# A change to a kernel

A Trainium2 kernel in raw Bass. Each change is traced through the code before it is run; then its result is given, and at the end why.

## The inputs

From the reference program:

~~~python
D_MODEL = 1024
BATCH = 1
SEQ = 512
DEPTH = 2
HEAD_DIM = 64
N_HEADS_A = 6
DILATED_PATTERNS = ((128, 1), (512, 4), (2048, 16))
N_HEADS_B = 6
Q_LORA_RANK = 384
KV_LORA_RANK = 256
QK_NOPE_DIM = 64
QK_ROPE_DIM = 32
V_HEAD_DIM = 64
ROPE_BASE = 10000.0
MLA_Q_BLOCK = 128
N_HEADS_C = 4
GRID_W = 64
NA_ROWS = 8
NA_COLS = 16
NA_COL_BLOCK = 16
NA_COL_SPAN = 32
WIDTH_A = N_HEADS_A * HEAD_DIM
WIDTH_B = N_HEADS_B * V_HEAD_DIM
WIDTH_C = N_HEADS_C * HEAD_DIM
MIX_WIDTH = WIDTH_A + WIDTH_B + WIDTH_C
SPLIT_SIZES = (WIDTH_A, WIDTH_A, WIDTH_A, Q_LORA_RANK, KV_LORA_RANK, QK_ROPE_DIM, WIDTH_C, WIDTH_C, WIDTH_C)
IN_COLS = sum(SPLIT_SIZES)
D_FF = 2816
N_EXPERTS = 8
TOP_K = 2
D_FF_EXPERT = 3584
MOE_BLOCK = 128
RMS_EPS = 1e-6
NEG_INF = -1e30
kernel_name = "hybrid_dilated_mla_neighbourhood_moe_encoder"
_drawn_inputs = setup_inputs
def setup_inputs(seed: int = 0) -> dict:
    key = jax.random.key(seed)
    ks = jax.random.split(key, 24)
    f32 = jnp.float32
    n_dense = (DEPTH + 1) // 2
    n_moe = DEPTH // 2
    res = (2 * DEPTH) ** -0.5
    def normal(k, shape, fan_in, gain=1.0):
        return jax.random.normal(k, shape, f32) * (gain * fan_in ** -0.5)
    def norm_gain(k, shape):
        return 1.0 + 0.02 * jax.random.normal(k, shape, f32)
    return {
        "x": jax.random.normal(ks[0], (BATCH, SEQ, D_MODEL), f32),
        "g_mix": norm_gain(ks[1], (DEPTH, D_MODEL)),
        "w_in": normal(ks[2], (DEPTH, D_MODEL, IN_COLS), D_MODEL),
        "g_q": norm_gain(ks[3], (DEPTH, Q_LORA_RANK)),
        "g_kv": norm_gain(ks[4], (DEPTH, KV_LORA_RANK)),
        "w_uq": normal(ks[5], (DEPTH, Q_LORA_RANK, N_HEADS_B * (QK_NOPE_DIM + QK_ROPE_DIM)), Q_LORA_RANK),
        "w_ukv": normal(ks[6], (DEPTH, KV_LORA_RANK, N_HEADS_B * (QK_NOPE_DIM + V_HEAD_DIM)), KV_LORA_RANK),
        "rpb": 0.1 * jax.random.normal(ks[7], (DEPTH, N_HEADS_C, 2 * NA_ROWS - 1, 2 * NA_COLS - 1), f32),
        "g_out_a": norm_gain(ks[8], (DEPTH, WIDTH_A)),
        "g_out_b": norm_gain(ks[9], (DEPTH, WIDTH_B)),
        "g_out_c": norm_gain(ks[10], (DEPTH, WIDTH_C)),
        "w_o": normal(ks[11], (DEPTH, MIX_WIDTH, D_MODEL), MIX_WIDTH, res),
        "g_ffn": norm_gain(ks[12], (DEPTH, D_MODEL)),
        "w1": normal(ks[13], (n_dense, D_MODEL, D_FF), D_MODEL),
        "w3": normal(ks[14], (n_dense, D_MODEL, D_FF), D_MODEL),
        "w2": normal(ks[15], (n_dense, D_FF, D_MODEL), D_FF, res),
        "w_router": normal(ks[16], (n_moe, D_MODEL, N_EXPERTS), D_MODEL),
        "e_w1": normal(ks[17], (n_moe, N_EXPERTS, D_MODEL, D_FF_EXPERT), D_MODEL),
        "e_w3": normal(ks[18], (n_moe, N_EXPERTS, D_MODEL, D_FF_EXPERT), D_MODEL),
        "e_w2": normal(ks[19], (n_moe, N_EXPERTS, D_FF_EXPERT, D_MODEL), D_FF_EXPERT, res),
        "g_final": norm_gain(ks[20], (D_MODEL,)),
    }
def setup_inputs(seed=0):
    import zlib
    import numpy as np
    out = dict(_drawn_inputs(seed))
    spreads = {}
    factors = {'g_q': 5.59,
     'g_kv': 3.313,
     'g_out_a': 4.992,
     'g_out_b': 4.04,
     'g_out_c': 5.026,
     'g_ffn': 3.173,
     'g_final': 2.965}
    for name, (base, spread) in spreads.items():
        noise = np.random.default_rng([zlib.crc32(name.encode()), seed]).standard_normal(out[name].shape)
        drawn = base * np.exp(spread * noise) if base else spread * noise
        out[name] = __import__('jax').numpy.asarray(drawn.astype(out[name].dtype))
    for name, factor in factors.items():
        out[name] = (out[name] * factor).astype(out[name].dtype)
    return out
~~~

## The kernel

This version passes the check below. Parts that the changes do not touch are left out, as marked.

~~~python
from contextlib import ExitStack
import concourse.bass as bass
from concourse import mybir
F32 = mybir.dt.float32
F32R = mybir.dt.float32r
U32 = mybir.dt.uint32
I32 = mybir.dt.int32
ALU = mybir.AluOpType
ACT = mybir.ActivationFunctionType
AX = mybir.AxisListType
P = 128
SEQ, D, LAYERS = 512, 1024, 2
NT = SEQ // P
ND = D // P
HD = 64
HA, HB, HC = 6, 6, 4
NH = HA + HB + HC
RQ, RKV, ROPE = 384, 256, 32
QKB = HD + ROPE
WA, WB, WC = HA * HD, HB * HD, HC * HD
IN_COLS = 3 * WA + RQ + RKV + ROPE + 3 * WC
COL_QA, COL_KA, COL_VA = 0, WA, 2 * WA
COL_B = 3 * WA
COL_QC = COL_B + RQ + RKV + ROPE
COL_KC, COL_VC = COL_QC + WC, COL_QC + 2 * WC
DB = RQ + RKV + ROPE
DFF = 2816
NE, DFE = 8, 3584
GRID, NAR, NAC = 64, 8, 16
EPS = 1e-6
NEG = -1e30
STRIP = 2 * SEQ - P
UNIT = 2 * P
NU = (2 * SEQ) // UNIT + NE - 1
PADW = 128
RING = 6144
T_ID = 0
T_EPS = T_ID + P
T_COS = T_EPS + 1
T_SIN = T_COS + NT * HB * 16
T_DIST = T_SIN + NT * HB * 16
T_AMASK = T_DIST + STRIP
T_CMASK = T_AMASK + STRIP
T_TRI = T_CMASK + GRID
T_ONES = T_TRI + P
T_UNIT = T_ONES + P
T_E = T_UNIT + NU * NE
T_W = T_E + NE
PAIRS = [("A", 0), ("A", 1), ("A", 2), ("B", 0), ("B", 1), ("B", 2), ("C", 0), ("C", 1)]
STEPS = NH * NT
FT = DFF // P
FE = DFE // P
ARENA = 25472
ROWS = 2 * D
FC = 4
CHUNKS = FE // FC
SLOTS = 7
SLOT = ND * FC * P
PARTS = 3 * CHUNKS
EHS = 4
GIVEN_GU, GIVEN_FREE, GIVEN_Y, GIVEN_TURN = FE, 4, 4, 2
Y_TURNS = {2: (0, 1), 4: (2, 3)}
CLASSES = [128, 132, 136, 140, 144, 148, 152, 156, 160, 168, 176, 184, 192, 208, 224, 256]
HIGH = -(1 << 12)
WS = 3
VS = 3
GROUPS = [(0, WA), (WA, WA + WB), (WA + WB, D)]
CH = DFF // UNIT
SLOPES = [2.0 ** (-8.0 * (h + 1) / HA) for h in range(HA)]
QSCALE = {"A": HD ** -0.5, "B": QKB ** -0.5, "C": HD ** -0.5}
ROT = 6
def front_jobs():
    j = []
    for t in range(NT + 1):
        j += [(("hT", t, i), "AD"[i]) for i in range(2)] if t < NT else []
        j += [(("cb", t - 1, i), "AD"[i]) for i in range(2)] if t else []
    j += [(("v", t, i), "AD"[i]) for t in range(NT) for i in range(2)]
    j += [(("cT", t, i), "AD"[i]) for t in range(NT) for i in range(2)]
    j += [(("qn", t, i), "A") for t in range(NT) for i in range(2)]
    j += [(("kvn", t, i), "D") for t in range(NT) for i in range(2)]
    j += prep_jobs(0)
    j += [(("S", 0), "D"), (("S", 1), "D")]
    for g in range(STEPS):
        if g + 2 < STEPS:
            j.append((("S", g + 2), "X" if PAIRS[(g + 2) // 8][0] == "B" else "D"))
        j.append((("PT", g), "AD"[g % 2]))
        p, k = g // 8, g % 8
        if p + 1 < len(PAIRS):
            j += prep_at(p + 1, k)
    for t in range(NT + 1):
        j += [(("yT", t, i), "AD"[i]) for i in range(2)] if t < NT else []
        j += [(("op", t - 1, 0), "D")] if t else []
    return j
def second_norm_jobs(l):
    j = []
    for t in range(NT + 2):
        j += [(("op", t, 1), "D")] if t < NT else []
        j += [(("h2", t - 1, i), "AD"[i]) for i in range(2)] if 1 <= t <= NT else []
        j += [(("lg", t - 2), "D")] if t >= 2 and l == LAYERS - 1 else []
    return j
def prep_jobs(p):
    if PAIRS[p][0] == "B":
        return [(("qk", p, w, i), "Q") for i in range(2) for w in range(2)]
    return [(("qk", p, w), "Q") for w in (1, 0)]
def prep_at(p, k):
    js = prep_jobs(p)
    at = [1, 2, 3, 4] if len(js) == 4 else [1, 3]
    return [js[at.index(k)]] if k in at else []
HIGH_AT = {1: [(1, 0)], 2: [(1, 1)], 3: [(0, 0), (0, 1)]}
LOW_AT = {1: [(1, 0)], 2: [(1, 1)], 3: [(0, 0)], 4: [(0, 1)]}
def parts_at(p, k, table):
    if PAIRS[p][0] == "B":
        return [name[2:] for name, _ in prep_at(p, k)]
    return table.get(k, [])
def dense_jobs():
    j = [((m, f), "AD"[m == "u"]) for f in range(FT) for m in ("g", "u")]
    j += [(("d", i, t), "D") for i in range(2) for t in range(NT)]
    return j
def moe_front_jobs():
    return [(("lt",), "D"), (("rk",), "D")]
def split_order():
    order = [("w", 0), ("w", 1), ("x", 0), ("w", 2), ("x", 1), ("x", 2), ("x", 3)]
    order += [("w", j) for j in range(WS, 2 * FT)] + [("h", 0), ("v", 0), ("v", 1)]
    for f in range(1, FT):
        order += [("h", f), ("v", f + 1)]
    return order + [("v", n) for n in range(FT + 1, 2 * FT)]
SPLITS = split_order()
def split_of(kind, j):
    return SPLITS.index((kind, j))
# ... lines 130 to 143 left out
    def bank(self, *name):
        return self.at[name] % ROT
    def filled(self, *name):
        return self.at[name] + 1
    def emptied(self, *name):
        return self.nth[self.at[name]]
def trunk(nc, a):
    J = Jobs()
    ctx = ExitStack()
    with ctx:
        def sb(name, cols, dt=F32, rows=P):
            return ctx.enter_context(nc.sbuf_tensor(name, [rows, cols], dt))
        def sem(name):
            return ctx.enter_context(nc.semaphore(name))
        ps = ctx.enter_context(nc.psum_tensor("ps", [P, 8, 512], F32))
        x = sb("x_rows", NT * D)
        hT_at = nc.sbuf_base
        hT = sb("hT", ND * SEQ)
# ... lines 162 to 167 left out
        A0 = sb("attention_arena", ARENA)
        off = [0]
        def part(n):
            s = off[0]
            off[0] += n
            assert off[0] <= ARENA, off[0]
            return A0[:, s:s + n]
# ... lines 175 to 182 left out
        x3 = x[:, :].rearrange("p (t d) -> p t d", t=NT)
# ... lines 184 to 209 left out
        ident = tab[:, T_ID:T_ID + P]
# ... lines 211 to 241 left out
        yrow = A0[:, ROWS:2 * ROWS].rearrange("p (b d) -> p b d", b=2)
# ... lines 243 to 245 left out
        eh = A0[:, at:at + EHS * UNIT].rearrange("p (f s) -> p f s", f=EHS)
        at += EHS * UNIT
        esil = A0[:, at:at + 2 * UNIT].rearrange("p (b s) -> p b s", b=2)
        at += 2 * UNIT
        logitT = A0[0:NE, at:at + SEQ]
        assert at + SEQ <= ARENA and EHS == NT
        h4 = on
        hot = A0[:, at - 2 * UNIT - EHS * UNIT:at - 2 * UNIT].rearrange("p (t s) -> p t s", t=NT)
        XT = hT[:, 0:ND * UNIT].rearrange("p (k s) -> p k s", k=ND)
        back = A0[:, 0:8 * D].rearrange("p (n d) -> p n d", n=2 * NT)
        used = [0]
        def rt(*shape):
            n = 1
            for d in shape:
                n *= d
            v = gains[:, 2 * D + used[0]:2 * D + used[0] + n]
            used[0] += n
            return v.rearrange("p (a b) -> p a b", a=shape[0]) if len(shape) == 2 else v
        logit, top, lot0, lot1, both = (rt(NT, NE) for _ in range(5))
        pick = rt(NT * NE).bitcast(U32).rearrange("p (t e) -> p t e", t=NT)
        rank, hit = rt(NT, NE), rt(NT, NE)
        pickf, slotf = rt(NT, 2), rt(NT, 2)
        gap, eg, den, g0, g1 = (rt(NT) for _ in range(5))
        tile_cnt = rt(NT, NE)
        cnt, more, units, incl, excl, first, tot = (rt(NE) for _ in range(7))
        past, owns, left = rt(NU, NE), rt(NU, NE), rt(NU, NE)
        planf = rt(3 * NU + 2)
        hot_at = rt(NT)
        plan = rt(3 * NU + 2).bitcast(I32)
        slot = rt(NT * 2).bitcast(U32)
        wr = rt(ND * NE).rearrange("p (k e) -> p k e", k=ND)
        rows_dram = nc.dram_tensor("rows_by_slot", [(NU + 2) * UNIT, D], F32).ap()
        y_dram = nc.dram_tensor("results_by_slot", [(NU + 1) * UNIT, D], F32).ap()
        pad_dram = nc.dram_tensor("padded_bias", [GRID, LAYERS * HC * 15, PADW], F32).ap()
        loaded = [sem("ring_loaded_0"), sem("ring_loaded_1")]
        tab_in, gains_in = sem("tables_loaded"), sem("gains_loaded")
        x_in = [sem(f"x_loaded_{t}") for t in range(NT)]
        ident_in, mix_in = sem("identity_loaded"), sem("first_gain_loaded")
# ... lines 284 to 302 left out
        fin_ready, sums_ready = sem("final_rows_ready"), sem("final_sums_ready")
        filled_before, router_in = sem("rows_filled_before_scatter"), sem("router_loaded")
        gates_sub, gates_exp, lots_ready = sem("gate_gap_ready"), sem("gate_exp_done"), sem("lots_ready")
        slots_ready, plan_ready, scattered = sem("slots_ready"), sem("plan_ready"), sem("rows_scattered")
        rows_in, slot_in = sem("unit_rows_loaded"), [sem(f"slot_loaded_{i}") for i in range(SLOTS)]
        turned, turn_out = sem("unit_turns_filled"), sem("unit_turns_emptied")
        gu_filled, e_silu, gu_free = sem("gate_up_filled"), sem("expert_silu_done"), sem("gate_up_banks_given")
        dn_done, y_out, y_stored = sem("down_steps_done"), sem("unit_results_emptied"), sem("results_stored")
        w2_used = sem("slices_of_w2_used")
        gathered = [sem(f"results_gathered_{t}") for t in range(NT)]
        hot_ready = sem("places_in_first_unit_ready")
        final_gain, idle_set = sem("final_gain_loaded"), sem("idle_rows_set")
        entries = []
        def wsrc(ap, c0, n):
            return ap[:, c0:c0 + n].rearrange("(k p) c -> p k c", p=P)
        def entry(key, loads, last):
            entries.append((key, loads, last))
        for l in range(LAYERS):
            w_in, w_uq, w_ukv, w_o = (a[n][l] for n in ("w_in", "w_uq", "w_ukv", "w_o"))
            entry((l, "b"), [(0, 8, DB, wsrc(w_in, COL_B, DB))], (l, "cb", NT - 1, 1))
# ... lines 323 to 347 left out
        def wview(key, i=0):
            n = n_of[key]
            o, k, c, _ = entries[n][1][i]
            s = (n % 2) * RING + o
            return ring[:, s:s + k * c].rearrange("p (k c) -> p k c", k=k)
        def layer_gains(l):
            return [(g_mix, a["g_mix"][l]), (g_ffn, a["g_ffn"][l]),
                    (g_out[:, 0:WA], a["g_out_a"][l]), (g_out[:, WA:WA + WB], a["g_out_b"][l]),
                    (g_out[:, WA + WB:], a["g_out_c"][l]), (g_q, a["g_q"][l]), (g_kv, a["g_kv"][l])]
        NG = 7
        block = ctx.enter_context(nc.Block())
        def parts_free(engine, kind, j):
            if kind == "w" and j >= WS:
                engine.wait_ge(filled, J.filled(0, "gu"[(j - WS) % 2], (j - WS) // 2))
            elif kind == "v" and j < VS:
                engine.wait_ge(filled, J.filled(0, "u", FT - 2 if j < 2 else FT - 1))
            elif kind == "v" and j - VS == FT - 1:
                engine.wait_ge(filled, J.filled(0, "d", 0, NT - 1))
            elif kind == "v":
                engine.wait_ge(w2_used, j - VS + 1 - (j - VS >= FT))
        @block.sync
        def _(sp):
            sp.dma_start(x3[:, 0, :], a["x"][0, 0:P, :]).then_inc(x_in[0], 16)
            sp.dma_start(tab[:, 0:T_COS], a["tables"][:, 0:T_COS]).then_inc(ident_in, 16)
            sp.dma_start(g_mix, a["g_mix"][0].partition_broadcast(P)).then_inc(mix_in, 16)
            sp.dma_start(x3[:, 1, :], a["x"][0, P:2 * P, :]).then_inc(x_in[1], 16)
            for n, (key, loads, last) in enumerate(entries):
                if n >= 2:
                    last_use = entries[n - 2][2]
                    if last_use[0] == "split":
                        sp.wait_ge(low_made, split_of(*last_use[1:]) + 1)
                    else:
                        sp.wait_ge(filled, J.filled(*last_use))
                for (o, k, c, src) in loads:
                    s = (n % 2) * RING + o
                    sp.dma_start(ring[:, s:s + k * c].rearrange("p (k c) -> p k c", k=k), src)\
                        .then_inc(loaded[n % 2], 16)
                if n == 0:
                    for t in range(2, NT):
                        sp.dma_start(x3[:, t, :], a["x"][0, t * P:(t + 1) * P, :]).then_inc(x_in[t], 16)
                    sp.dma_start(tab[:, T_COS:], a["tables"][:, T_COS:]).then_inc(tab_in, 16)
            L = LAYERS - 1
            def load_part(e, p):
                c, m = divmod(p, 3)
                if m < 2:
                    src = a[("e_w1", "e_w3")[m]][0][e][:, c * FC * P:(c + 1) * FC * P].rearrange("(k p) c -> p k c", p=P)
                    sp.dma_start(gate_up[p % SLOTS], src).then_inc(slot_in[p % SLOTS], 16)
                else:
                    src = a["e_w2"][0][e][c * FC * P:(c + 1) * FC * P, :].rearrange("(f p) c -> p f c", p=P)
                    sp.dma_start(down[p % SLOTS], src).then_inc(slot_in[p % SLOTS], 16)
            def slot_used(u, p):
                c, m = divmod(p, 3)
                sp.wait_ge(dn_done if m == 2 else gu_filled, u * FE + (c * FC + FC + GIVEN_GU))
            sp.wait_ge(pv_done, LAYERS * STEPS)
            for p in range(SLOTS - 3):
                load_part(0, p)
            assert n_of[(L, "o", 0)] % 2 == 1
            sp.wait_ge(filled, J.filled(L, "op", NT - 1, 0))
            load_part(0, SLOTS - 3)
            sp.wait_ge(filled, J.filled(L, "op", NT - 1, 1))
            load_part(0, SLOTS - 2)
            load_part(0, SLOTS - 1)
            sp.wait_ge(plan_ready, 1)
            n_units = sp.value_load(plan[0:1, 2 * NU:2 * NU + 1], min_val=1, max_val=NU)
            with sp.Fori(0, NU) as u:
                with sp.If(u < n_units):
                    e = sp.value_load(plan[0:1, bass.ds(u, 1)], min_val=0, max_val=NE - 1)
                    nxt = sp.value_load(plan[0:1, bass.ds(u + 2 * NU + 1, 1)], min_val=0, max_val=NE - 1)
                    for p in range(SLOTS, PARTS):
                        slot_used(u, p - SLOTS)
                        load_part(e, p)
                    with sp.If(u + 1 < n_units):
                        for p in range(SLOTS):
                            slot_used(u, PARTS - SLOTS + p)
                            load_part(nxt, p)
                    sp.sem_inc(idle_set, 16)
                with sp.Else():
                    sp.dma_start(y_dram[bass.ds(u * UNIT + UNIT, UNIT), :], a["x"][0][0:UNIT, :]).then_inc(idle_set, 16)
            for t in range(NT):
                sp.wait_ge(fin_ready, t + 1)
                sp.dma_start(a["out"][0][t * P:(t + 1) * P, :], x3[:, t, :]).then_inc(out_done, 16)
            sp.wait_ge(out_done, 16 * NT)
        @block.gpsimd
        def _(pool):
# ... lines 432 to 444 left out
            for l in range(LAYERS):
                for n in range(HA + HC):
# ... lines 447 to 461 left out
                    else:
# ... lines 463 to 471 left out
                        cm = tab[:, T_CMASK:T_CMASK + GRID].unsqueeze(1).to_broadcast([P, 14, GRID])
                        nc.gpsimd.tensor_tensor(b3, b3, cm, ALU.add).then_inc(strip_ready, 1)
                if l == 0:
                    for i in range((NU + 1) * UNIT // SEQ):
# ... lines 476 to 485 left out
            for t in range(NT):
                for j in range(2):
                    pool.indirect_dma_start(rows_dram, bass.IndirectOffsetOnAxis(ap=slot[:, 2 * t + j:2 * t + j + 1], axis=0),
                                            h4[:, t, :], None).then_inc(scattered, 16)
            pool.wait_ge(plan_ready, 1)
            n_units = pool.value_load(plan[0:1, 2 * NU:2 * NU + 1], min_val=1, max_val=NU)
            pool.wait_ge(scattered, 16 * 2 * NT)
            with pool.Fori(0, NU) as u:
                with pool.If(u < n_units):
                    pool.wait_ge(turned, u * 8 + 4)
                    pool.dma_start(rows, rows_dram[bass.ds(u * UNIT + 2 * UNIT, UNIT), :]
                                   .rearrange("(b p) d -> p b d", p=P)).then_inc(rows_in, 16)
            pool.wait_ge(y_stored, n_units * 16 + 32)
            pool.sem_inc(idle_set, 16)
            pool.wait_ge(idle_set, NU * 16 + 16)
            for t in range(NT):
                for j in range(2):
                    pool.indirect_dma_start(back[:, 2 * t + j, :], None, y_dram,
                                            bass.IndirectOffsetOnAxis(ap=slot[:, 2 * t + j:2 * t + j + 1], axis=0))\
                        .then_inc(gathered[t], 16)
            for t in range(NT):
                pool.wait_ge(gathered[t], 32)
        @block.tensor
        def _(pe):
            pe.wait_ge(ident_in, 16)
            def take(*name):
                n = J.at[name]
                if n >= ROT:
                    pe.wait_ge(emptied[J.who[n - ROT]], J.nth[n - ROT])
                return ps[:, n % ROT, :]
            def arrived(key):
                n = n_of[key]
                pe.wait_ge(loaded[n % 2], full_at[n])
            def emptied_upto(*name):
                pe.wait_ge(emptied[J.who[J.at[name]]], J.emptied(*name))
            def turn(job, srcs):
                b = take(*job)
                for i, s in enumerate(srcs):
                    w = s.shape[1]
                    last = nc.tensor.transpose(b[0:w, i * P:(i + 1) * P], s, ident)
                last.then_inc(filled, 1)
            def rows_times(job, lhsT, w, kt, t, c0, n):
                b = take(*job)
                for k in range(kt):
                    last = nc.tensor.matmul(b[:, 0:n], lhsT[:, k, t * P:(t + 1) * P], w[:, k, c0:c0 + n],
                                            start=(k == 0), stop=(k == kt - 1))
                last.then_inc(filled, 1)
            def cols_times(job, w, c0, ks):
                b = take(*job) if 0 in ks else ps[:, J.bank(*job), :]
                for k in ks:
                    last = nc.tensor.matmul(b[:, :], w[:, k, c0:c0 + P], hT3[:, k, :],
                                            start=(k == 0), stop=(k == ND - 1))
                if ND - 1 in ks:
                    last.then_inc(filled, 1)
            def parts_made(n):
                pe.wait_ge(low_made, n + 1)
                pe.wait_ge(high_made, n + 1)
            def norm_turn(l, name, t):
                rows = h4 if name == "h2" else mixed
                pe.wait_ge(h_ready, (2 * l + (name == "h2")) * NT + t + 1)
                for i in range(2):
                    turn((l, name, t, i), [rows[:, t, (4 * i + k) * P:(4 * i + k + 1) * P] for k in range(4)])
            def turned_rows_stored(l, name, t):
                emptied_upto(l, name, t, 0)
                emptied_upto(l, name, t, 1)
            def prep(l, name, ks=range(ND)):
                p, w = name[1], name[2]
                kind, pp = PAIRS[p]
                if kind == "B":
                    h = 2 * pp + name[3]
                    src = kvn4 if w else qn4
                    turn((l,) + name, [src[:, t, h, 0:QKB] for t in range(NT)])
                    return
                key = (l, "qk" + kind)
                arrived(key)
                cols_times((l,) + name, wview(key), (WA if kind == "A" else WC) * w + P * pp, ks)
            def logits(t):
                turned_rows_stored(LAYERS - 1, "h2", t)
                b = take(LAYERS - 1, "lg", t)
                for k in range(ND):
                    last = nc.tensor.matmul(b[0:NE, 0:P], wr[:, k, :], hT3[:, k, t * P:(t + 1) * P],
                                            start=(k == 0), stop=(k == ND - 1))
                last.then_inc(filled, 1)
# ... lines 569 to 684 left out
                        def product(f, t):
                            v = v_parts[(i * FT + f) % VS]
                            parts = ((hl3[f], 0), (hh3[:, f, :], 1), (hh3[:, f, :], 0))
                            for n, (h, j) in enumerate(parts):
                                last = nc.tensor.matmul(banks[t], h[:, t * P:(t + 1) * P], v[:, j, :],
                                                        start=(f == 0 and n == 0), stop=(f == FT - 1 and n == 2))
                            return last
# ... lines 692 to 719 left out
            nc.tensor.matmul(b[:, 0:NT * NE], tri, every, start=True, stop=True)
            nc.tensor.matmul(b[:, P:P + NT * NE], ones, every, start=True, stop=True).then_inc(filled, 1)
            pe.wait_ge(emptied["D"], J.emptied(l, "rk"))
            for i in range(4):
                pe.wait_ge(turn_out, i - 1 + GIVEN_TURN)
                for k in range(2):
                    for t in range(NT):
# ... lines 727 to 734 left out
            def rows_turned(i):
                for k in range(2):
                    for r in range(2):
                        last = nc.tensor.transpose(ps[:, 6 + i % 2, (2 * k + r) * P:(2 * k + r + 1) * P],
                                                   rows[:, r, (2 * i + k) * P:(2 * i + k + 1) * P], ident)
                last.then_inc(turned, 1)
            def next_rows_turned(u, i):
                pe.wait_ge(rows_in, u * 16 + 16)
                pe.wait_ge(turn_out, u * 8 + (4 + i + 3 + GIVEN_TURN))
                rows_turned(i)
            def results_turned(u, i):
                pe.wait_ge(y_out, u * 4 + GIVEN_Y)
                pe.wait_ge(turn_out, u * 8 + (i + 3 + GIVEN_TURN))
                for r in range(2):
                    for k in range(2):
                        last = nc.tensor.transpose(ps[:, 6 + i % 2, (2 * r + k) * P:(2 * r + k + 1) * P],
                                                   yT[:, 2 * i + k, r * P:(r + 1) * P], ident)
                last.then_inc(turned, 1)
            def part_in(u, p):
                pe.wait_ge(slot_in[p % SLOTS], (u * (PARTS // SLOTS) + (p // SLOTS + 1)) * 16)
            def gate_up_step(u, f, n):
                c, i = divmod(f, FC)
                pe.wait_ge(gu_free, u * FE + (f - 1 + GIVEN_FREE))
                for m in range(2):
                    if i == 0:
                        part_in(u, 3 * c + m)
                    w = gate_up[(3 * c + m) % SLOTS]
                    for k in range(ND):
                        last = nc.tensor.matmul(ps[:, f % 2, m * UNIT:m * UNIT + n], w[:, k, i * P:(i + 1) * P],
                                                XT[:, k, 0:n], start=(k == 0), stop=(k == ND - 1))
                last.then_inc(gu_filled, 1)
            def down_step(u, f, n):
                c, i = divmod(f, FC)
                if i == 0:
                    part_in(u, 3 * c + 2)
                if f == 0:
                    pe.wait_ge(y_out, u * 4 + GIVEN_Y)
                pe.wait_ge(gu_free, u * FE + (f + 1 + GIVEN_FREE))
                w = down[(3 * c + 2) % SLOTS]
                for d in range(ND):
                    at = (d % 2) * UNIT
                    last = nc.tensor.matmul(ps[:, 2 + d // 2, at:at + n], w[:, i, d * P:(d + 1) * P], eh[:, f % EHS, 0:n],
                                            start=(f == 0 and d % 2 == 0), stop=(f == FE - 1), skip_group_check=True)
                last.then_inc(dn_done, 1)
            def unit_body(u, n):
                pe.wait_ge(turn_out, u * 8 + (4 + GIVEN_TURN))
                for f in range(FE):
                    if f == FE - 1:
# ... lines 783 to 797 left out
            def body_of(n):
                return f"unit_of_up_to_{n}"
# ... lines 800 to 813 left out
                    more = f"over_{i + 1}" if i + 2 < len(CLASSES) else body_of(CLASSES[-1])
                    pe.br_lt(held, n + 1, on_true=body_of(n), on_false=more)
            for n in reversed(CLASSES):
                with nc.body(body_of(n), valid_engines=only_pe):
                    u = pe.snap(at_unit, min_val=0, max_val=NU - 1)
                    back = unit_body(u, n)
                    pe.addr_align(256, offset=255, max_nops=0)
                    pe.br("unit_next").branch_hint(back)
            nc.switch_bb("units_done")
            for i in range(4):
                results_turned(n_units, i)
        @block.scalar
        def _(act):
            def bank(*name):
                act.wait_ge(filled, J.filled(*name))
                return ps[:, J.bank(*name), :]
            def copy_out(dst, job, n=512):
                nc.scalar.copy(dst, bank(*job)[:, 0:n]).then_inc(emptied["A"], 1)
            roots = [0, 0]
            def root(n):
                roots[0] += 1
                act.wait_ge(sq_done, roots[0])
                nc.scalar.activation(rms[:, 0:n], ssq[:, 0:n], ACT.Sqrt).then_inc(rms_ready, 1)
            links = [0]
            def square(src, col, scratch=hr[:, 1, :]):
                n = src.shape[1]
                if links[0]:
                    act.wait_ge(act_link, links[0])
                links[0] += 1
                nc.scalar.activation(scratch[:, 0:n], src, ACT.Square, scale=n ** -0.5,
                                     accum_out=ssq[:, col:col + 1]).then_inc(act_link, 1)
            def own_root(c0, c1):
                roots[1] += 1
                act.wait_ge(act_link, links[0])
                nc.scalar.activation(rms[:, c0:c1], ssq[:, c0:c1], ACT.Sqrt, bias=eps).then_inc(rms_ready, 1)
            def x_root(t, *scratch):
                square(x3[:, t, :], t, *scratch)
                own_root(t, t + 1)
            def group(l, i):
                c0, c1 = GROUPS[i]
                act.wait_ge(o_out, l * NH + c1 // HD)
                for t in range(NT):
                    square(on[:, t, c0:c1], 3 * t + i)
            act.wait_ge(ident_in, 16)
            def split(job):
                l, name, t, i = job
                return hT3[:, 4 * i:4 * i + 4, t * P:(t + 1) * P]
# ... lines 861 to 873 left out
            def prep_high(l, p, ks):
                for k in ks:
                    for w, i in parts_at(p, k, HIGH_AT):
                        high_of_head(l, p, w, i)
            def first_norm_turned(l, t):
                if t < NT:
                    copy_out(split((l, "hT", t, 0)), (l, "hT", t, 0))
                if t:
                    copy_out(cn[:, t - 1, 0:RQ], (l, "cb", t - 1, 0), RQ)
            def second_norm_turned(l, t):
                copy_out(split((l, "h2", t, 0)), (l, "h2", t, 0))
                if l == 0:
                    high_part("x", t)
            def high_part(kind, j):
# ... lines 888 to 897 left out
                src = high[:, n % 2] if kind in "xw" else high[:, n % 2].rearrange("p k c -> p (k c)")[:, 0:SEQ]
                nc.scalar.copy(dst, src).then_inc(high_made, 1)
            def expo(l, g):
                h, t = divmod(g, NT)
                act.wait_ge(nmax_ready, l * STEPS + g + 1)
                if l * STEPS + g >= 3:
                    ll, gg = divmod(l * STEPS + g - 3, STEPS)
                    act.wait_ge(filled, J.filled(ll, "PT", gg))
                if t == 0 and l * NH + h >= 2:
                    act.wait_ge(o_out, l * NH + h - 1)
                src = ps[:, J.bank(l, "S", g), :] if PAIRS[h // 2][0] == "B" else sc[:, g % 2, :]
                nc.scalar.activation(pr[:, g % 3, :], src, ACT.Exp, bias=nmx[:, g % 4:g % 4 + 1],
                                     accum_out=ls[:, h % 2, t:t + 1]).then_inc(emptied["X"], 1)
            for l in range(LAYERS):
# ... lines 912 to 934 left out
                for g in range(STEPS):
                    if g % 2 == 0:
                        b = bank(l, "PT", g)
                        if l * STEPS + g >= 2:
                            act.wait_ge(pv_done, l * STEPS + g - 1)
                        nc.scalar.copy(pt[:, 0, :], b).then_inc(emptied["A"], 1)
                    if g + 2 < STEPS:
                        expo(l, g + 2)
# ... lines 943 to 971 left out
            act.wait_ge(gates_sub, 1)
            nc.scalar.activation(eg, gap, ACT.Exp).then_inc(gates_exp, 1)
            act.wait_ge(plan_ready, 1)
            act.sem_inc(turn_out, GIVEN_TURN)
            act.sem_inc(y_stored, 16)
            n_units = act.value_load(plan[0:1, 2 * NU:2 * NU + 1], min_val=1, max_val=NU)
            def rows_out(u, i, before):
                act.wait_ge(turned, u * 8 + (before + i + 1))
                nc.scalar.copy(XT[:, 2 * i:2 * i + 2, :], ps[:, 6 + i % 2, :]).then_inc(turn_out, 1)
            def results_out(u, i):
                act.wait_ge(turned, u * 8 + (4 + i + 1))
                if i == 0:
                    act.wait_ge(y_stored, u * 16 + 16)
                nc.scalar.copy(yrow[:, :, 2 * P * i:2 * P * (i + 1)],
                               ps[:, 6 + i % 2, :].rearrange("p (r c) -> p r c", r=2)).then_inc(turn_out, 1)
                if i == 3:
                    act.wait_ge(turn_out, u * 8 + (8 + GIVEN_TURN))
                    act.dma_start(y_dram[bass.ds(u * UNIT, UNIT), :].rearrange("(b p) d -> p b d", p=P), yrow)\
                        .then_inc(y_stored, 16)
            for i in range(4):
                rows_out(0, i, 0)
            act.wait_ge(scattered, 16 * 2 * NT)
            with act.Fori(0, NU) as u:
                with act.If(u < n_units):
                    for f in range(FE):
                        act.wait_ge(gu_filled, u * FE + (f + 1 + GIVEN_GU))
                        act.wait_ge(gu_free, u * FE + (f - 1 + GIVEN_FREE))
                        nc.scalar.activation(esil[:, f % 2, :], ps[:, f % 2, 0:UNIT], ACT.Silu).then_inc(e_silu, 1)
                        for i in Y_TURNS.get(f, ()):
                            results_out(u, i)
                    for i in range(4):
                        rows_out(u, i, 8)
            for i in range(4):
                results_out(n_units, i)
            for t in range(NT):
                act.wait_ge(sums_ready, t + 1)
                x_root(t)
        @block.vector
        def _(dve):
            links = [0]
            def link(ins):
                links[0] += 1
                ins.then_inc(dve_link, 1)
                dve.wait_ge(dve_link, links[0])
            def bank(*name):
                dve.wait_ge(filled, J.filled(*name))
                return ps[:, J.bank(*name), :]
            def copy_out(dst, job, n=512):
                nc.vector.tensor_copy(dst, bank(*job)[:, 0:n]).then_inc(emptied["D"], 1)
            def square(src, scratch, col, width):
                link(nc.vector.tensor_tensor_reduce(scratch, src, src, 1.0 / width, 0.0, ALU.mult, ALU.add,
                                                    ssq[:, col:col + 1]))
            roots = [0]
            def roots_in(c0, c1):
                roots[0] += 1
                dve.wait_ge(rms_ready, roots[0])
                link(nc.vector.reciprocal(rr[:, c0:c1], rms[:, c0:c1]))
            def inverse(n):
                nc.vector.tensor_scalar(ssq[:, 0:n], ssq[:, 0:n], EPS, None, ALU.add).then_inc(sq_done, 1)
                roots_in(0, n)
            def norm_rows(l, name, gain, ready, between):
                out = h4 if name == "h2" else mixed
                def normed(t):
                    roots_in(t, t + 1)
                    nc.vector.scalar_tensor_tensor(out=out[:, t, :], in0=x3[:, t, :], scalar=rr[:, t:t + 1],
                                                   in1=gain, op0=ALU.mult, op1=ALU.mult).then_inc(h_ready, 1)
                if name == "h2":
                    for t in range(NT + 2):
# ... lines 1040 to 1085 left out
            def prep_low(l, p, ks):
                for k in ks:
                    for w, i in parts_at(p, k, LOW_AT):
                        low_of_head(l, p, w, i)
# ... lines 1090 to 1110 left out
            def head_out(l, h):
                p, i = divmod(h, 2)
                kind, pp = PAIRS[p]
                dve.wait_ge(emptied["X"], l * STEPS + NT * h + NT)
                link(nc.vector.reciprocal(rl[:, h % 2, :], ls[:, h % 2, :]))
                dve.wait_ge(pv_done, l * STEPS + NT * h + NT)
                c = ROPE if kind == "B" else HD * i
                o = ps[:, ROT + h % 2, :].rearrange("p (t c) -> p t c", t=NT)[:, :, c:c + HD]
                r = rl[:, h % 2, :].unsqueeze(2).to_broadcast([P, NT, HD])
                nc.vector.tensor_tensor(on[:, :, h * HD:(h + 1) * HD], o, r, ALU.mult).then_inc(o_out, 1)
            def rotate(x1, x2, cos, sin, n):
                w = [sc_flat[:, i * 384:i * 384 + n * 16].rearrange("p (n c) -> p n c", c=16) for i in range(2)]
                w += [st_flat[:, i * 384:i * 384 + n * 16].rearrange("p (n c) -> p n c", c=16) for i in range(2)]
                for dst, s, f in ((w[0], x1, cos), (w[1], x2, sin), (w[2], x1, sin), (w[3], x2, cos)):
                    last = nc.vector.tensor_tensor(dst, s, f, ALU.mult)
                link(last)
                nc.vector.tensor_tensor(x1, w[0], w[1], ALU.subtract)
                return nc.vector.tensor_tensor(x2, w[2], w[3], ALU.add)
            sc_flat = soft[:, 5 * SEQ:7 * SEQ]
            st_flat = soft[:, 3 * SEQ:5 * SEQ]
            def add_to_x(l, job, t, i):
                xs = x3[:, t, 512 * i:512 * i + 512]
                nc.vector.tensor_tensor(xs, bank(l, *job), xs, ALU.add).then_inc(emptied["D"], 1)
# ... lines 1134 to 1166 left out
            def attention_added(t):
                add_to_x(l, ("op", t, 1), t, 1)
                if l == 0 and t < WS:
                    low_part("w", t)
            def second_norm_between(t):
                if 1 <= t <= NT:
                    copy_out(hT3[:, 4:8, (t - 1) * P:t * P], (l, "h2", t - 1, 1))
                    if l == 0:
                        low_part("x", t - 1)
                if t >= 2 and l == LAYERS - 1:
                    logits_out(t - 2)
            def logits_out(t):
                V.tensor_copy(logitT[:, t * P:(t + 1) * P], bank(LAYERS - 1, "lg", t)[0:NE, 0:P])\
                    .then_inc(emptied["D"], 1)
            tt, V = nc.vector.tensor_tensor, nc.vector
            for l in range(LAYERS):
                def latent(t):
                    copy_out(cn[:, t, RQ:DB], (l, "cb", t, 1), RKV + ROPE)
# ... lines 1185 to 1217 left out
                        nc.vector.tensor_copy(kv[:, :, QKB:160], b[:, :, 1, :]).then_inc(emptied["D"], 1)
# ... lines 1219 to 1236 left out
                        nc.vector.tensor_copy(pt[:, 1, :], b).then_inc(emptied["D"], 1)
# ... lines 1238 to 1282 left out
            link(last)
            tt(gap, top[:, :, 1], top[:, :, 0], ALU.subtract).then_inc(gates_sub, 1)
            link(V.tensor_copy(pickf, pick[:, :, 0:2]))
            eno = tab[:, T_E:T_E + NE].unsqueeze(1).to_broadcast([P, NT, NE])
            for j, lot in enumerate((lot0, lot1)):
                last = tt(lot, eno, pickf[:, :, j:j + 1].to_broadcast([P, NT, NE]), ALU.is_equal)
            link(last)
            tt(both, lot0, lot1, ALU.add).then_inc(lots_ready, 1)
            dve.wait_ge(gates_exp, 1)
            link(V.tensor_scalar(den, eg, 1.0, None, ALU.add))
# ... lines 1293 to 1296 left out
            V.tensor_copy(tile_cnt, b[:, P:P + NT * NE].rearrange("p (t e) -> p t e", t=NT)).then_inc(emptied["D"], 1)
# ... lines 1298 to 1315 left out
            for j, lot in enumerate((lot0, lot1)):
                link(tt(hit, lot, rank, ALU.mult))
                link(V.tensor_reduce(slotf[:, :, j], hit, AX.X, ALU.add))
            V.tensor_scalar(slot, slotf.rearrange("p t j -> p (t j)"), float(UNIT), None, ALU.add).then_inc(slots_ready, 1)
            unit = tab[:, T_UNIT:T_UNIT + NU * NE].rearrange("p (u e) -> p u e", u=NU)
            def over(v):
                return v.unsqueeze(1).to_broadcast([P, NU, NE])
# ... lines 1323 to 1332 left out
            link(V.tensor_scalar(planf[:, NU:2 * NU], planf[:, NU:2 * NU], float(UNIT), None, ALU.min))
            V.tensor_copy(planf[:, 2 * NU + 1:3 * NU], planf[:, 1:NU])
            V.memset(planf[:, 3 * NU:3 * NU + 2], 0.0)
            link(V.tensor_copy(planf[:, 2 * NU:2 * NU + 1], incl[:, NE - 1:NE]))
            V.tensor_copy(plan, planf).then_inc(plan_ready, 1)
            dve.wait_ge(plan_ready, 1)
            dve.wait_ge(emptied["D"], J.emptied(l, "rk"))
            V.memset(yT.rearrange("p k s -> p (k s)"), 0.0).then_inc(y_out, GIVEN_Y)
            dve.sem_inc(gu_free, GIVEN_FREE)
            n_units = dve.value_load(plan[0:1, 2 * NU:2 * NU + 1], min_val=1, max_val=NU)
            with dve.Fori(0, NU) as u:
                with dve.If(u < n_units):
                    for f in range(FE):
                        dve.wait_ge(e_silu, u * FE + (f + 1))
                        dve.wait_ge(dn_done, u * FE + (f - EHS + 1 + GIVEN_GU))
                        tt(eh[:, f % EHS, :], ps[:, f % 2, UNIT:2 * UNIT], esil[:, f % 2, :], ALU.mult).then_inc(gu_free, 1)
                    dve.wait_ge(dn_done, u * FE + (FE + GIVEN_GU))
                    dve.wait_ge(turned, u * 8 + 8)
                    for i in range(4):
                        V.tensor_copy(yT[:, 2 * i:2 * i + 2, :].rearrange("p k s -> p (k s)"), ps[:, 2 + i, :]).then_inc(y_out, 1)
            dve.wait_ge(final_gain, 16)
            for t in range(NT + 1):
                if t < NT:
                    dve.wait_ge(gathered[t], 32)
                    for j, gt in enumerate((g0, g1)):
                        last = V.scalar_tensor_tensor(out=x3[:, t, :], in0=back[:, 2 * t + j, :], scalar=gt[:, t:t + 1],
                                                      in1=x3[:, t, :], op0=ALU.mult, op1=ALU.add)
                        if j == 0:
                            link(last)
                    last.then_inc(sums_ready, 1)
                if t:
                    roots_in(t - 1, t)
                    V.scalar_tensor_tensor(out=x3[:, t - 1, :], in0=x3[:, t - 1, :], scalar=rr[:, t - 1:t],
                                           in1=g_mix, op0=ALU.mult, op1=ALU.mult).then_inc(fin_ready, 1)
def shape_tables():
    import numpy as np
    tab = np.zeros((P, T_W), np.float32)
    tab[:, T_ID:T_ID + P] = np.eye(P)
    tab[:, T_EPS] = EPS
# ... lines 1372 to 1389 left out
_INS = ["x", "g_mix", "w_in", "g_q", "g_kv", "w_uq", "w_ukv", "rpb", "g_out_a", "g_out_b", "g_out_c", "w_o",
        "g_ffn", "w1", "w3", "w2", "w_router", "e_w1", "e_w3", "e_w2", "g_final"]
def kernel(**inputs):
# ... lines 1393 to 1398 left out
    for name in _INS + ["tables"]:
        v = shape_tables() if name == "tables" else _np.ascontiguousarray(inputs[name])
        arrays[f"in_{name}_dram"] = v
        aps[name] = nc.dram_tensor(f"in_{name}_dram", v.shape, _mybir.dt.from_np(v.dtype), kind="ExternalInput").ap()
    aps["out"] = nc.dram_tensor("out_0_dram", (1, SEQ, D), F32, kind="ExternalOutput").ap()
# ... lines 1404 to 1407 left out
~~~

## The check

Each version is built for the chip and then run in the instruction-level simulator with its race detector on. The run must end, and the outputs must be finite and agree with the reference within bounds. A version can fail by a data race, a semaphore race, a deadlock, NaN or inf, wrong values, a read of memory that it has not written, or a refusal by the build. The simulator fills memory that was never written with NaN and refuses most reads of bytes that still belong to an earlier tile.

## Change 1, to the kernel above

~~~diff
--- before.py
+++ after.py
@@ -69,6 +69,7 @@
 SLOPES = [2.0 ** (-8.0 * (h + 1) / HA) for h in range(HA)]
 QSCALE = {"A": HD ** -0.5, "B": QKB ** -0.5, "C": HD ** -0.5}
 ROT = 6
+LAST_BANKS = [(2, 3, 4, 5), (0, 1, 2, 3)]
 def front_jobs():
     j = []
     for t in range(NT + 1):
@@ -252,7 +253,9 @@
         h4 = on
         hot = A0[:, at - 2 * UNIT - EHS * UNIT:at - 2 * UNIT].rearrange("p (t s) -> p t s", t=NT)
         XT = hT[:, 0:ND * UNIT].rearrange("p (k s) -> p k s", k=ND)
-        back = A0[:, 0:8 * D].rearrange("p (n d) -> p n d", n=2 * NT)
+        back = A0[:, 4 * D:12 * D].rearrange("p (n d) -> p n d", n=2 * NT)
+        gate_rows = hT[:, ND * UNIT:ND * UNIT + NT * UNIT].rearrange("p (t s) -> p t s", t=NT)
+        gate_cols = hT[:, ND * UNIT + NT * UNIT:].rearrange("p (r s) -> p r s", r=2)
         used = [0]
         def rt(*shape):
             n = 1
@@ -271,6 +274,9 @@
         past, owns, left = rt(NU, NE), rt(NU, NE), rt(NU, NE)
         planf = rt(3 * NU + 2)
         hot_at = rt(NT)
+        last_at, in_last, last_hit, last_gate, gate_part = rt(1), rt(NT, 2), rt(NT, 2), rt(NT), rt(NT)
+        early_f, last_place = rt(NT, 2), rt(NT)
+        early = rt(NT * 2).bitcast(U32)
         plan = rt(3 * NU + 2).bitcast(I32)
         slot = rt(NT * 2).bitcast(U32)
         wr = rt(ND * NE).rearrange("p (k e) -> p k e", k=ND)
@@ -310,6 +316,9 @@
         dn_done, y_out, y_stored = sem("down_steps_done"), sem("unit_results_emptied"), sem("results_stored")
         w2_used = sem("slices_of_w2_used")
         gathered = [sem(f"results_gathered_{t}") for t in range(NT)]
+        early_ready, gates_placed = sem("early_slots_ready"), sem("gates_of_last_unit_placed")
+        gates_turned, gates_out = sem("gates_of_last_unit_turned"), sem("gates_of_last_unit_emptied")
+        last_summed, last_added = sem("last_unit_sums_filled"), sem("last_unit_first_halves_added")
         hot_ready = sem("places_in_first_unit_ready")
         final_gain, idle_set = sem("final_gain_loaded"), sem("idle_rows_set")
         entries = []
@@ -495,13 +504,16 @@
                     pool.wait_ge(turned, u * 8 + 4)
                     pool.dma_start(rows, rows_dram[bass.ds(u * UNIT + 2 * UNIT, UNIT), :]
                                    .rearrange("(b p) d -> p b d", p=P)).then_inc(rows_in, 16)
-            pool.wait_ge(y_stored, n_units * 16 + 32)
+            pool.wait_ge(early_ready, 1)
+            pool.wait_ge(y_stored, n_units * 16 + 16)
+            pool.wait_ge(dn_done, n_units * FE + (GIVEN_GU - 8))
+            pool.wait_ge(gu_filled, n_units * FE + (GIVEN_GU - 4))
             pool.sem_inc(idle_set, 16)
             pool.wait_ge(idle_set, NU * 16 + 16)
             for t in range(NT):
                 for j in range(2):
                     pool.indirect_dma_start(back[:, 2 * t + j, :], None, y_dram,
-                                            bass.IndirectOffsetOnAxis(ap=slot[:, 2 * t + j:2 * t + j + 1], axis=0))\
+                                            bass.IndirectOffsetOnAxis(ap=early[:, 2 * t + j:2 * t + j + 1], axis=0))\
                         .then_inc(gathered[t], 16)
             for t in range(NT):
                 pool.wait_ge(gathered[t], 32)
@@ -820,8 +832,23 @@
                     pe.addr_align(256, offset=255, max_nops=0)
                     pe.br("unit_next").branch_hint(back)
             nc.switch_bb("units_done")
+            pe.wait_ge(gates_placed, NT)
+            for r in range(2):
+                for t in range(NT):
+                    last = nc.tensor.transpose(ps[:, r, t * P:(t + 1) * P], gate_rows[:, t, r * P:(r + 1) * P], ident)
+                last.then_inc(gates_turned, 1)
             for i in range(4):
                 results_turned(n_units, i)
+            pe.wait_ge(gates_out, 2)
+            for half in range(2):
+                pe.wait_ge(turn_out, n_units * 8 + (2 * half + 2 + GIVEN_TURN))
+                for t in range(NT):
+                    if half and t >= 2:
+                        pe.wait_ge(last_added, t - 1)
+                    for r in range(2):
+                        last = nc.tensor.matmul(ps[:, LAST_BANKS[half][t], :], gate_cols[:, r, t * P:(t + 1) * P],
+                                                yrow[:, r, half * 512:(half + 1) * 512], start=(r == 0), stop=(r == 1))
+                    last.then_inc(last_summed, 1)
         @block.scalar
         def _(act):
             def bank(*name):
@@ -978,13 +1005,13 @@
             def rows_out(u, i, before):
                 act.wait_ge(turned, u * 8 + (before + i + 1))
                 nc.scalar.copy(XT[:, 2 * i:2 * i + 2, :], ps[:, 6 + i % 2, :]).then_inc(turn_out, 1)
-            def results_out(u, i):
+            def results_out(u, i, store=True):
                 act.wait_ge(turned, u * 8 + (4 + i + 1))
                 if i == 0:
                     act.wait_ge(y_stored, u * 16 + 16)
                 nc.scalar.copy(yrow[:, :, 2 * P * i:2 * P * (i + 1)],
                                ps[:, 6 + i % 2, :].rearrange("p (r c) -> p r c", r=2)).then_inc(turn_out, 1)
-                if i == 3:
+                if i == 3 and store:
                     act.wait_ge(turn_out, u * 8 + (8 + GIVEN_TURN))
                     act.dma_start(y_dram[bass.ds(u * UNIT, UNIT), :].rearrange("(b p) d -> p b d", p=P), yrow)\
                         .then_inc(y_stored, 16)
@@ -1001,8 +1028,11 @@
                             results_out(u, i)
                     for i in range(4):
                         rows_out(u, i, 8)
+            for r in range(2):
+                act.wait_ge(gates_turned, r + 1)
+                nc.scalar.copy(gate_cols[:, r, :], ps[:, r, :]).then_inc(gates_out, 1)
             for i in range(4):
-                results_out(n_units, i)
+                results_out(n_units, i, store=False)
             for t in range(NT):
                 act.wait_ge(sums_ready, t + 1)
                 x_root(t)
@@ -1339,6 +1369,21 @@
             dve.wait_ge(emptied["D"], J.emptied(l, "rk"))
             V.memset(yT.rearrange("p k s -> p (k s)"), 0.0).then_inc(y_out, GIVEN_Y)
             dve.sem_inc(gu_free, GIVEN_FREE)
+            link(V.tensor_scalar(last_at, incl[:, NE - 1:NE], float(UNIT), -float(UNIT), ALU.mult, ALU.add))
+            link(V.tensor_scalar(in_last, slotf, last_at[:, 0:1], None, ALU.is_ge))
+            link(V.tensor_scalar(early_f, in_last, -1.0, 1.0, ALU.mult, ALU.add))
+            link(V.scalar_tensor_tensor(out=early_f, in0=slotf, scalar=float(UNIT), in1=early_f,
+                                        op0=ALU.add, op1=ALU.mult))
+            V.tensor_copy(early, early_f.rearrange("p t j -> p (t j)")).then_inc(early_ready, 1)
+            link(V.tensor_scalar(last_hit, slotf, last_at[:, 0:1], place[:, 0:1], ALU.subtract, ALU.add))
+            link(tt(last_hit, last_hit, in_last, ALU.mult))
+            link(V.tensor_reduce(last_place, last_hit, AX.X, ALU.add))
+            link(tt(last_gate, in_last[:, :, 0], g0, ALU.mult))
+            link(tt(gate_part, in_last[:, :, 1], g1, ALU.mult))
+            link(tt(last_gate, last_gate, gate_part, ALU.add))
+            for t in range(NT):
+                V.tensor_scalar(gate_rows[:, t, :], place, last_place[:, t:t + 1], last_gate[:, t:t + 1],
+                                ALU.is_equal, ALU.mult).then_inc(gates_placed, 1)
             n_units = dve.value_load(plan[0:1, 2 * NU:2 * NU + 1], min_val=1, max_val=NU)
             with dve.Fori(0, NU) as u:
                 with dve.If(u < n_units):
@@ -1351,15 +1396,21 @@
                     for i in range(4):
                         V.tensor_copy(yT[:, 2 * i:2 * i + 2, :].rearrange("p k s -> p (k s)"), ps[:, 2 + i, :]).then_inc(y_out, 1)
             dve.wait_ge(final_gain, 16)
+            for t in range(NT):
+                dve.wait_ge(gathered[t], 32)
+                for j, gt in enumerate((g0, g1)):
+                    link(V.scalar_tensor_tensor(out=x3[:, t, :], in0=back[:, 2 * t + j, :], scalar=gt[:, t:t + 1],
+                                                in1=x3[:, t, :], op0=ALU.mult, op1=ALU.add))
+            def last_sum(half, t):
+                dve.wait_ge(last_summed, NT * half + t + 1)
+                part = x3[:, t, half * 512:(half + 1) * 512]
+                return tt(part, ps[:, LAST_BANKS[half][t], :], part, ALU.add)
+            for t in range(NT):
+                last_sum(0, t).then_inc(last_added, 1)
             for t in range(NT + 1):
                 if t < NT:
-                    dve.wait_ge(gathered[t], 32)
-                    for j, gt in enumerate((g0, g1)):
-                        last = V.scalar_tensor_tensor(out=x3[:, t, :], in0=back[:, 2 * t + j, :], scalar=gt[:, t:t + 1],
-                                                      in1=x3[:, t, :], op0=ALU.mult, op1=ALU.add)
-                        if j == 0:
-                            link(last)
-                    last.then_inc(sums_ready, 1)
+                    dve.wait_ge(last_added, NT)
+                    last_sum(1, t).then_inc(sums_ready, 1)
                 if t:
                     roots_in(t - 1, t)
                     V.scalar_tensor_tensor(out=x3[:, t - 1, :], in0=x3[:, t - 1, :], scalar=rr[:, t - 1:t],
~~~

### Trace

1. Hunks in order.
- `LAST_BANKS` gives half 0 PSUM banks 2 to 5 and half 1 banks 0 to 3.
- `back` moves from arena columns 0:8D to 4D:12D. `gate_rows` and `gate_cols` take hT columns 2048:3072 and 3072:4096.
- `rt` gains 45 columns: `last_at`, `in_last`, `last_hit`, `last_gate`, `gate_part`, `early_f`, `last_place`, `early`.
- Six semaphores are added.
- gpsimd waits on `early_ready`, one store fewer in `y_stored`, `dn_done` and `gu_filled`, then gathers with `early`.
- PE, after the units: gate transposes into banks 0 and 1, `results_turned`, then 16 matmuls from `gate_cols` and `yrow`.
- ScalarE copies `gate_cols`; the last `results_out` no longer stores.
- VectorE computes the gates before its loop. After it, it adds the gathered rows, then half 0, then half 1.

2. Do the `rt` columns and hT fit? With the printed bases, `gains` must hold g_mix, g_ffn, g_out, g_q and g_kv, about 3712 columns, so about 1664 lie past 2D. The old use is near 790, and 45 more is small. hT has 8*512 = 4096 columns; XT takes 0:2048, and the two new views take 1024 each. The earlier readers of the upper half are the router matmuls on `hT3`. VectorE writes `gate_rows` only after reading their banks and waiting `emptied["D"]` up to "rk". Ordered.

3. Does `back` overwrite weights still in use? `yrow` is 2048:4096, so `back` at 4096:12288 clears it. The slot views are in left-out lines; two slots of 4096 columns fit that range, presumably slots 0 and 1. Their last parts are p = 14 (chunk 4, w2, steps 16 to 19) and p = 15 (chunk 5, w1, steps 20 to 23). In the last unit, `dn_done` after step f is n*28 + f + 1, counting the initial 28. The wait n*28 + 20 means f = 19 is done. The wait `gu_filled` at n*28 + 24 means f = 23 is done. The numbers suit exactly those slots, and no later part is loaded, since `u + 1 < n_units` is false.

4. Does `y_stored` at n*16 + 16 have its increments? ScalarE gives 16, and `results_out(u, 3)` stores once in each of n units. Total n*16 + 16, so there is no deadlock. The first store is of zeroed `yT` into block 0. `early` becomes `(slotf + 256) * (1 - in_last)`, so a row of the last unit gathers row 0, which is zero. Repeated source rows are permitted in a gather.

5. Is all of `y_dram` written? It has n_units + 1 blocks from stores before, and blocks n_units + 1 to NU come from the SP `Else`. With `store=False`, block n_units now has no printed writer. No `early` index points there: those lots are sent to row 0. Whether the simulator examines the whole source of an indirect DMA is not shown; the idle fill makes it conceivable. A left-out gpsimd loop over `(NU + 1) * UNIT // SEQ` may also fill it. This stays a possible G, not a finding.

6. VectorE gate chain. `last_at` = 256*units - 256. `in_last`, `early_f`, `last_hit`, `last_place` and `last_gate` are each linked before their reader. The two picks of a token are different experts and the last unit belongs to one, so at most one lot counts. `place` is defined in lines left out; adding `place[:, 0:1]` matches an index row with a per-partition offset, and nothing printed contradicts it. SBUF operands and [P, 1] fp32 scalars are legal on VectorE.

7. Gate transposes in banks 0 and 1. The last users are Silu reads and VectorE multiplies. If `unit_body` runs every `down_step`, step 27 waits `gu_free` at u*28 + 32, meaning all 28 multiplies of that unit plus 4 given. Each multiply waited on `e_silu`. ScalarE then copies each bank after `gates_turned`, and PE waits `gates_out` 2 before its matmuls. Closed.

8. Banks of the sums. Half 0 uses banks 2 to 5, freed by `y_out` n*4 + 4 in `results_turned`. Half 1 uses 0, 1, 2, 3; for t = 2 the wait is `last_added` 1 (bank 2 read) and for t = 3 it is 2 (bank 3 read). Each group spans a full bank with `start` on r = 0, so no group clears another's bits, as the Trainium skill describes for a zero region. Closed.

9. Does PE read `yrow` only after ScalarE has written it? Count `turn_out`: `act.sem_inc(turn_out, GIVEN_TURN)` gives 2, `rows_out(0, i, 0)` gives 4, and each unit gives 8 (four results, four rows). After n units it stands at 8n + 6. The final `results_out(n_units, i)` then brings it to 8n + 7, 8n + 8, 8n + 9, 8n + 10. The store's own line confirms this: `act.wait_ge(turn_out, u * 8 + (8 + GIVEN_TURN))` is 8u + 10 after i = 3.
The new line is `pe.wait_ge(turn_out, n_units * 8 + (2 * half + 2 + GIVEN_TURN))`: 8n + 4 for half 0 and 8n + 6 for half 1. Both are met before any of the final copies.

10. Does another wait cover this? For half 0, `results_turned(n_units, 3)` waited `n*8 + (3 + 3 + 2)` = 8n + 8, which is copies i = 0 and 1, columns 0:512. Half 0 reads exactly those. Covered by accident.
For half 1, columns 512:1024 come from copies i = 2 and 3, at 8n + 9 and 8n + 10. PE has seen at most 8n + 8. `gates_out` is incremented by ScalarE before those copies. The t = 0 and t = 1 matmuls of half 1 have no further wait. For t = 2 and 3, `last_added` follows VectorE's half 0 sums, which follow PE's half 0 and the gathers, not ScalarE's copies. So nothing orders ScalarE's `nc.scalar.copy(yrow[:, :, 2 * P * i:...])` for i = 2, 3 against PE's reads of `yrow[:, r, 512:1024]`. The Trainium skill's overview states that engines run in parallel and order only through semaphores; in-order PE completion does not bind ScalarE.

11. Remaining places. `sums_ready` follows half 1 of tile t, and half 0 is complete through `last_added` 4, so `x_root` reads finished rows. The final scaling waits on `rms_ready`. The old gather waits moved with their adds, and every add is linked. No deadlock appears.

12. Weighing: the missing order on `yrow` columns 512:1024 stands on every schedule, since the wait value is 4 too low and no other wait reaches it. The unwritten block of `y_dram` would be met earlier, but depends on simulator behaviour not shown. The forecast is a data race between ScalarE's last copies into `yrow` and PE's half 1 matmuls.

Verdict before the run: it fails with a data race (chance of passing: 4 in 100).

### Result

The version failed with a data race.

~~~text
RaceCondition: Single-core race (core 0)
READ(attention_arena) without proper synchronization with prior op WRITE(attention_arena) which is Activation instruction #842, but this READ is only synchronized with Activation instructions through #841.
Prior Instruction I-22043 : ACT TensorCopy wait:S[unit_turns_filled]>=R[Activation_tmp_22040] out=[dt.float32@attention_arena_set+2560:[[25472, 128], [1024, 2], [1, 256]]] in=[dt.float32@ps_set+3072:[[4096, 128], [1, 512]]]  update:S[unit_turns_emptied]++1
Current Instruction I-20311 :  PE Matmult wait:S[unit_turns_emptied]>=R[PE_tmp_20275] out=[dt.float32@ps_set:[[4096, 128], [1, 512]]] in=[dt.float32@attention_arena_set+2560:[[25472, 128], [1, 512]], dt.float32@hT_set+3072:[[4096, 128], [1, 128]]] start_tensor_calc=True stop_tensor_calc=False tile_size=(128, 128) tile_position=(0, 0) 
~~~

## Trying a fix

Steps 9 and 10 found it. Activation #842 copies i = 2 to `yrow`, arena +2560; the PE read there is half 1, t = 0, into bank 0. Its wait, 8n + 6, counts no final copy: `2 * half + 2` must be `2 * half + 6`, giving 8n + 8 and 8n + 10.

~~~diff
--- before.py
+++ after.py
@@ -842,5 +842,5 @@
             pe.wait_ge(gates_out, 2)
             for half in range(2):
-                pe.wait_ge(turn_out, n_units * 8 + (2 * half + 2 + GIVEN_TURN))
+                pe.wait_ge(turn_out, n_units * 8 + (2 * half + 6 + GIVEN_TURN))
                 for t in range(NT):
                     if half and t >= 2:
~~~

Half 0 now waits for copies i = 0 and 1, half 1 for all four. The last value, 8n + 10, is exactly what ScalarE reaches, and PE issues all four `results_turned` earlier, so no deadlock arises. Two risks remain: block n_units of `y_dram`, which has no printed writer, if the gather's whole source is examined, and the gate values through `place`, defined in left-out lines. Neither showed before this race, so a pass is likely. Chance of passing: 84 in 100.

The patched version passed the check.

The pass confirms the recounted value: half 1 now waits for 8n + 10. This cures the fault. For half 0 the new 8n + 8 repeats what `results_turned(n_units, 3)` already waited for. The matmuls of half 1 need copies 2 and 3, so no needed overlap is given up. The forecast's "Neither showed before this race" could clear neither risk: the failing run's message does not show that its gathers had run, and its outputs were not compared. The outputs of the passing run do clear the gate values. The patched version was not run on a chip.

## Why change 1 failed

The Trainium skill's architecture overview gives the rule: engines run in parallel and only semaphores order them. Nothing else orders this read, so a chip may multiply old `yrow` data (not run). Before the change the printed lines show no PE read of `yrow`. Its reader there is ScalarE's store, which waits for 8u + 10, that is 8n + 10 for the last one.

The trace in hindsight. Steps 9 and 10 decided it and hold.

Step 2 (the size of `gains`), step 3 (slot views), step 5 (the gpsimd fill loop), step 6 (`place`) and step 7 (`unit_body`) rested on left-out lines. The patched version keeps the lines that these steps weighed, and it passed the check with them. That includes step 5's possible second fault: block n_units of `y_dram` still has no printed writer, and the check did not refuse it. Whether a left-out line fills the block, or the check looks only at the gathered rows, the runs do not tell.

To carry over. When an engine newly reads a buffer that another engine fills, recount the semaphore from its initial grant through the last trip and check that the reader's waits up to each read, earlier ones included, count the copy of every column range read, not just the first half.
